# A change to a kernel

A Trainium2 kernel in raw Bass. Each change is traced through the code before it is run; then its result is given, and at the end why.

## The inputs

From the reference program:

~~~python
D_MODEL = 1024
BATCH = 1
SEQ = 512
DEPTH = 2
D_MIX = D_MODEL
N_DIRS = 2
DN_HEADS = 4
DN_DK = 128
DN_DV = 128
DN_KEY = DN_HEADS * DN_DK
DN_VAL = DN_HEADS * DN_DV
DN_CONV = 5
DN_CHUNK = 64
HY_WIDTH = D_MIX - DN_VAL
HY_ORDER = 2
HY_SHORT = 3
HY_EMB = 33
HY_FILTER_HIDDEN = 64
HY_DIRS = 2
HY_FAST_DECAY_PCT = 0.3
HY_SLOW_DECAY_PCT = 1.5
HY_DECAY_TARGET = 1e-2
D_FF = 2816
RMS_EPS = 1e-6
_O_Q = DN_KEY
_O_K = 2 * DN_KEY
_O_V = _O_K + DN_VAL
_O_Z = _O_V + DN_VAL
_O_B = _O_Z + N_DIRS * DN_HEADS
_O_A = _O_B + N_DIRS * DN_HEADS
D_IN = _O_A + 3 * HY_WIDTH
IN_SPLITS = (_O_Q, _O_K, _O_V, _O_Z, _O_B, _O_A)
N_MIXERS = 2
N_ATTN_LAYERS = (DEPTH + 1) // 2
N_POOL_LAYERS = DEPTH // 2
GRID_W = 64
EPS = 1e-6
HEAD_DIM = 64
N_HEADS = D_MODEL // HEAD_DIM
N_KV_HEADS = 4
GQA_GROUP = N_HEADS // N_KV_HEADS
Q_BLOCK = 128
ROPE_THETA = 10000.0
ROPE_PAIRS = HEAD_DIM // 4
QKV_DIM = (N_HEADS + 2 * N_KV_HEADS) * HEAD_DIM
POOL_WINDOWS = (2, 4, 8, 16)
MEM_LEN = 256
def setup_inputs(seed=0):
    out = dict(first_inputs(seed))
    for name, value in second_inputs(seed + 1).items():
        if name != "x":
            out[name + "_2"] = value
    return out
def setup_inputs(seed=0):
    import zlib
    import numpy as np
    out = dict(_drawn_inputs(seed))
    spreads = {}
    factors = {'ffn1_norm': 2.858,
     'dn_norm': 4.247,
     'hy_f_freq': 7.313,
     'hy_norm': 2.939,
     'ffn2_norm': 4.752,
     'attn_norm_2': 5.619,
     'attn_q_gain_2': 8.0,
     'attn_k_gain_2': 8.0,
     'xattn_norm_2': 7.494,
     'mem_norm_2': 5.213,
     'ffn_conv_b_2': 8.218,
     'pool_norm_2': 2.741,
     'pool_scale_2': 2.694,
     'ffn_norm_2': 3.156}
    for name, (base, spread) in spreads.items():
        noise = np.random.default_rng([zlib.crc32(name.encode()), seed]).standard_normal(out[name].shape)
        drawn = base * np.exp(spread * noise) if base else spread * noise
        out[name] = __import__('jax').numpy.asarray(drawn.astype(out[name].dtype))
    for name, factor in factors.items():
        out[name] = (out[name] * factor).astype(out[name].dtype)
    return out
~~~

## The kernel

This version passes the check below. Parts that the changes do not touch are left out, as marked.

~~~python
import math
from contextlib import ExitStack, contextmanager
import numpy as np
import concourse.bass as bass
from concourse import mybir
F32 = mybir.dt.float32
F32R = mybir.dt.float32r
ACT = mybir.ActivationFunctionType
ALU = mybir.AluOpType
AXIS = mybir.AxisListType
P = 128
T = 512
D = 1024
DEPTH = 2
KD = D // P
# ... lines 16 to 18 left out
HEADS = 4
DIRS = 2
DN_CONV = 5
# ... lines 22 to 24 left out
HY_CONV = 3
# ... lines 26 to 28 left out
A_HEADS, A_KV, A_DIM = 16, 4, 64
MEM = 256
MT = MEM // P
X_HEADS, X_DIM = 4, 256
POOL_WINDOWS = (2, 4, 8, 16)
C_FFN1, C_MIX, C_FFN2 = 0, 8, 16
C_DNCONV = 24
C_HYCONV = C_DNCONV + 12 * DN_CONV
C_HYBIAS = C_HYCONV + 12 * HY_CONV
# ... lines 38 to 41 left out
N_COLS = C_DTB + 8
# ... lines 43 to 48 left out
class Stage:
    ended = []
    def __init__(self, nc, name, settle=False):
# ... lines 52 to 58 stand in the diff
        return self
    def sem(self, what):
        if what not in self.made:
            self.made[what] = self.sems.enter_context(self.nc.semaphore(f"{self.name}_{what}"))
        return self.made[what]
    def sb(self, name, shape, dtype=F32):
        return self.ctx.enter_context(self.nc.sbuf_tensor(f"{self.name}_{name}", shape, dtype))
    def __exit__(self, *exc):
        self.block.__exit__(*exc)
        if exc[0] is None:
# ... lines 69 to 81 left out
    def free():
# ... lines 83 to 88 left out
    def sem(self, what):
        return self.stage.sem(self.prefix + what)
class Steps:
    def __init__(self, eng, sem):
        self.eng, self.sem, self.count, self.base = eng, sem, 0, 0
    def then_wait(self, ins):
        ins.then_inc(self.sem, 1)
        self.count += 1
        self.eng.wait_ge(self.sem, self.base + self.count)
    @contextmanager
    def loop(self, i, turns, per_turn):
        before, self.base, self.count = self.base + self.count, self.base + self.count + i * per_turn, 0
        yield
        assert self.count == per_turn, self.count
        self.base, self.count = before + turns * per_turn, 0
# ... lines 104 to 111 left out
UNIT = 2 * KD * P
# ... lines 113 to 116 left out
class Early:
    def __init__(self, nc, ctx, m, name, src, first, slots=(0, 1), kind=None, ahead=AHEAD):
        self.nc, self.m, self.src, self.first, self.slots, self.kind = nc, m, src, first, slots, kind
# ... lines 120 to 123 left out
    def load(self, sp, S, turns=None):
        for slot in self.slots:
            if turns is not None:
                sp.wait_ge(S.sem(f"w_split{slot}"), turns)
            sp.dma_start(self.m.w_raw[:, slot, :], self.src[self.first + slot]).then_inc(self.loaded[slot], 16)
    def load_more(self, sp, S):
        for slot in range(2):
            sp.wait_ge(S.sem("next_split"), slot + 1)
            sp.dma_start(self.m.w_raw[:, slot, :], self.src[self.first + 2 + slot]).then_inc(self.more[slot], 16)
    def split_act(self, act, S, used=None, slot=0):
        if used is not None:
            act.wait_ge(*used)
        act.wait_ge(self.loaded[slot], 16)
        self.nc.scalar.activation(self.m.w_hi[:, slot, :], self.m.w_raw[:, slot, :], ACT.Copy)\
            .then_inc(S.sem("next_hi"), 1)
    def split_dve(self, dve, S, slot=0):
        dve.wait_ge(S.sem("next_hi"), slot + 1)
        self.nc.vector.tensor_tensor(self.m.w_lo[:, slot, :], self.m.w_raw[:, slot, :],
                                     self.m.w_hi[:, slot, :].bitcast(F32), ALU.subtract)\
            .then_inc(S.sem("next_split"), 1)
    def second_act(self, act, S, used=None):
# ... lines 145 to 149 left out
    def products(self, pe, S, mean=None):
        nc, m = self.nc, self.m
        pe.wait_ge(S.sem("next_split"), 1)
        if self.kind == "pairs":
# ... lines 154 to 159 left out
            if mean is None:
                pe.wait_ge(S.sem("squares"), 1)
# ... lines 162 to 164 left out
        elif self.kind == "rows":
# ... lines 166 to 171 left out
            pe.wait_ge(S.sem("squares"), 1)
# ... lines 173 to 175 left out
        elif self.kind == "pool":
# ... lines 177 to 179 left out
            pe.wait_ge(S.sem("squares"), 1)
            token_squares_pe(nc, m, m.ssq, 0)
    def out_products(self, pe, S, slot, j, tiles=range(KD // 2, KD), start=True):
# ... lines 183 to 188 left out
class Ring:
    def __init__(self, S, m, early):
        self.raw, self.hi, self.lo, self.early = m.w_raw, m.w_hi, m.w_lo, early
        for slot in range(2):
# ... lines 193 to 195 left out
    def loads(self, sp, S, src, first, turns, base, width=UNIT):
        with sp.Fori(0, turns) as i:
            for slot in range(2):
                sp.wait_ge(S.sem(f"w_split{slot}"), i + base)
                sp.dma_start(self.raw[:, slot, 0:width], src[first + 2 * i + slot])\
                    .then_inc(S.sem(f"w_loaded{slot}"), 16)
    def begin_act(self, act, nc, S):
        act.sem_inc(S.sem("w_hi0"), 1)
        if self.early.kind is not None:
            act.sem_inc(S.sem("w_hi1"), 1)
# ... lines 206 to 208 left out
    def begin_dve(self, dve, nc, S):
        dve.sem_inc(S.sem("w_split0"), 1)
        if self.early.kind is not None:
            dve.sem_inc(S.sem("w_split1"), 1)
        else:
            self.split_dve(dve, nc, S, 1, 0)
    def split_act(self, act, nc, S, slot, turn, width=UNIT):
        act.wait_ge(S.sem(f"w_loaded{slot}"), 16 * turn)
        nc.scalar.activation(self.hi[:, slot, 0:width], self.raw[:, slot, 0:width], ACT.Copy)\
            .then_inc(S.sem(f"w_hi{slot}"), 1)
    def split_dve(self, dve, nc, S, slot, turn, width=UNIT):
        dve.wait_ge(S.sem(f"w_hi{slot}"), turn + 1)
        nc.vector.tensor_tensor(self.lo[:, slot, 0:width], self.raw[:, slot, 0:width],
                                self.hi[:, slot, 0:width].bitcast(F32), ALU.subtract)\
            .then_inc(S.sem(f"w_split{slot}"), 1)
    def tile(self, slot, n):
        return self.hi[:, slot, n * P:(n + 1) * P], self.lo[:, slot, n * P:(n + 1) * P]
def square_dve(nc, m, steps, d, done=None):
    steps.then_wait(nc.vector.tensor_tensor(m.sq[:, :], m.x[:, d, :], m.x[:, d, :], ALU.mult))
    last = nc.vector.tensor_tensor(m.ssq[:, :], m.ssq[:, :], m.sq[:, :], ALU.add)
    if done is None:
        steps.then_wait(last)
    else:
        last.then_inc(done, 1)
def mean_square(nc, m):
# ... lines 234 to 243 stand in the diff
    steps.then_wait(nc.vector.scalar_tensor_tensor(tmp, square, eps, tmp, op0=ALU.add, op1=ALU.mult))
    steps.then_wait(nc.vector.tensor_scalar(tmp, tmp, -0.5, 1.5, ALU.mult, ALU.add))
    steps.then_wait(nc.vector.tensor_tensor(y, y, tmp, ALU.mult))
def hidden_act(act, nc, m, S, d, gain):
    act.wait_ge(S.sem("x_new"), d + 1)
    nc.scalar.activation(m.h_hi[:, d, :], m.x[:, d, :], ACT.Copy, scale=gain(d)).then_inc(S.sem("next_h_hi"), 1)
# ... lines 250 to 253 left out
def residual_dve(dve, nc, m, S, steps, d, psum, scale, gain, free=None):
    xd = m.x[:, d, :]
    nc.vector.scalar_tensor_tensor(xd, psum, scale, xd, op0=ALU.mult, op1=ALU.add).then_inc(S.sem("x_new"), 1)
    dve.wait_ge(S.sem("x_new"), d + 1)
    if free is not None:
        dve.sem_inc(free, 1)
    if d < KD - 1:
        square_dve(nc, m, steps, d)
    if gain is not None:
        hidden_dve(dve, nc, m, S, d, gain)
    if d == KD - 1:
# ... lines 265 to 272 stand in the diff
                [(j, k) for j in range(2) for k in left]:
            w_hi, w_lo = ring.tile(slot, j * KD + k)
            last = product3(nc, m.bank[bank + 2 * slot + j][:, :], w_hi, w_lo, *x_tiles(k),
                            start=(k == 0 and not begun), stop=(k == left[-1]))
            if k == left[-1]:
                last.then_inc(S.sem(f"w_used{slot}" if j else f"tile_done{slot}"), 1)
        if after is not None:
            after(slot)
def free_banks(dve, S, free="pair_free"):
    for slot in range(2):
        dve.sem_inc(S.sem(f"{free}{slot}"), 1)
def out_stage(nc, m, early, name, w, first, gain, then, renorm=None):
    turns = KD // 4
    with Stage(nc, name) as S:
        ring = Ring(S, m, early)
        @S.block.sync
        def _(sp):
            if early.more is None:
                ring.loads(sp, S, w, first + 2, turns - 1, 1)
            then.load(sp, S, turns)
        @S.block.tensor
        def _(pe):
            if renorm is not None:
                mean_square(nc, m).then_inc(S.sem("mean_square"), 1)
            for i in range(turns):
                pair_pe(pe, nc, m, S, ring, i, 0, lambda k: (m.o_hi[:, k, :], m.o_lo[:, k, :]), bank=OUT_BANK,
                        first=early.kind if i == 0 else None)
            then.products(pe, S)
        @S.block.scalar
        def _(act):
            ring.begin_act(act, nc, S)
# ... lines 304 to 309 stand in the diff
                    if i + 1 < turns:
                        act.wait_ge(S.sem(f"w_used{slot}"), i + 1)
                        ring.split_act(act, nc, S, slot, i + 1)
                    elif slot == 0:
                        then.split_act(act, S, (S.sem("w_used0"), turns))
                    hidden_act(act, nc, m, S, 4 * i + 2 * slot + 1, gain)
            then.second_act(act, S, (S.sem("w_used1"), turns))
        @S.block.vector
        def _(dve):
# ... lines 319 to 323 left out
            for i in range(turns):
                for slot in range(2):
                    for j in range(2):
# ... lines 327 to 330 left out
                        dve.wait_ge(S.sem(f"w_used{slot}" if j else f"tile_done{slot}"), i + 1)
# ... lines 332 to 339 left out
def gated_ffn(nc, m, early, name, w_pair, pair_first, w_down, down_first, scale, own_gain, gain, then, inner=None):
    half = NF // 2
    half_width = half * P
    turns = NF // 2
    sevens = turns - PLAIN
    th, kh, quarter = T // 2, KD // 2, KD // 2 * P
    first, later = slice(0, th), slice(th, T)
    B11, B21, B22, T1, T4, T2, T3 = range(7)
    P1, P2, U2, U3 = range(4)
    with Stage(nc, name) as S:
        ring = Ring(S, m, early)
# ... lines 351 to 380 left out
        def _(sp):
            ring.loads(sp, S, w_pair, pair_first + 2, turns - 1, 1)
            ring.loads(sp, S, w_down, down_first, KD, turns, half_width)
            if then is not None:
                then.load(sp, S, turns + KD)
        @S.block.tensor
        def _(pe):
# ... lines 388 to 398 left out
            def seven(r):
# ... lines 400 to 411 left out
                product(last_one, T3, summed(2)).then_inc(S.sem("w_used0"), 1)
            pair_pe(pe, nc, m, S, ring, 0, 0, h_tile, first="pairs", free="banks_free")
# ... lines 414 to 419 left out
            def down(d, b, i, split=False):
                pe.wait_ge(S.sem(f"down_free{b}"), i + 1)
                for slot in range(2):
                    pe.wait_ge(S.sem(f"w_split{slot}"), d + turns + 1)
# ... lines 424 to 430 left out
                    last.then_inc(S.sem(f"w_used{slot}"), 1)
# ... lines 432 to 440 left out
        def _(pool):
            with pool.Fori(0, sevens) as r:
                pool.wait_ge(S.sem("w_used0"), r + PLAIN)
# ... lines 444 to 458 left out
        def _(act):
# ... lines 460 to 468 left out
            def split_next(slot, i, width):
                act.wait_ge(S.sem(f"w_used{slot}"), i)
                ring.split_act(act, nc, S, slot, i, width)
            def quarters(i, r):
                act.wait_ge(S.sem("w_used0"), r + PLAIN)
# ... lines 474 to 482 left out
            def inside(r, i, width):
# ... lines 484 to 486 left out
                split_next(1, i + 1, width)
# ... lines 488 to 490 left out
                act.wait_ge(S.sem(f"act_raw{f % 2}"), f // 2 + 1)
                nc.scalar.activation(a_hi[:, f, :], a_raw[:, f, :], ACT.Copy).then_inc(S.sem("act_hi"), 1)
# ... lines 493 to 500 stand in the diff
            for n in (0, 1, 3):
                nc.scalar.activation(sum_hi[:, n, :, :], sum_raw[:, n, :, :], ACT.Copy).then_inc(S.sem("sums_hi"), 1)
            for k in range(kh):
                nc.scalar.activation(sum_hi[:, 2, k, :], sum_raw[:, 2, k, :], ACT.Copy, scale=own_gain(k))\
                    .then_inc(S.sem("sums_hi"), 1)
            quarters(PLAIN - 1, 0)
            with act.Fori(0, sevens - 1) as i:
                inside(i, i + (PLAIN - 1), UNIT)
                quarters(i + PLAIN, i + 1)
            inside(sevens - 1, turns - 2, UNIT)
            split_next(0, turns, half_width)
            silu(0, turns - 1)
            for f in range(9):
                act_hi(f)
            silu(1, turns - 1)
# ... lines 516 to 521 stand in the diff
                        act.wait_ge(S.sem(f"w_used{slot}"), d + turns + 1)
                        ring.split_act(act, nc, S, slot, d + turns + 1, half_width)
                    elif slot == 0:
                        then.split_act(act, S, (S.sem("w_used0"), turns + KD))
                hidden_act(act, nc, m, S, d, gain)
                if inner is not None:
                    if d:
                        act.wait_ge(S.sem("inner_summed"), d)
                    nc.scalar.activation(inner_sq, m.x[:, d, :], ACT.Square, scale=inner(d))\
# ... lines 531 to 533 left out
        def _(dve):
            steps = Steps(dve, S.sem("dve_steps"))
            ring.begin_dve(dve, nc, S)
# ... lines 537 to 543 stand in the diff
                    .then_inc(S.sem(f"gate_scaled{slot}"), 1)
            def gated_plain(slot, i):
                dve.wait_ge(S.sem(f"gate_silu{slot}"), i + 1)
                dve.wait_ge(S.sem(f"w_used{slot}"), i + 1)
# ... lines 548 to 550 left out
                dve.sem_inc(S.sem(f"banks_free{slot}"), 1)
            def scaled(r):
                dve.wait_ge(S.sem("w_used0"), r + PLAIN + 1)
# ... lines 554 to 559 left out
                nc.vector.tensor_tensor(gate[:, :], gate[:, :], m.rb[:, :], ALU.mult).then_inc(S.sem("gate_scaled0"), 1)
# ... lines 561 to 594 left out
            def act_rest(f):
                dve.wait_ge(S.sem("act_hi"), f + 1)
# ... lines 597 to 604 stand in the diff
                                                      op0=ALU.mult, op1=ALU.add)
            last.then_inc(S.sem("sums_raw"), 1)
# ... lines 607 to 632 left out
            with dve.Fori(0, sevens - 1) as i:
                inside(i, i + (PLAIN - 1), UNIT)
                quarters(i + 1, lambda: scaled(i), lambda: gated(i))
            inside(sevens - 1, turns - 2, UNIT)
            scaled(sevens - 1)
            ring.split_dve(dve, nc, S, 0, turns, half_width)
# ... lines 639 to 641 left out
            scaled_plain(1, turns - 1)
            gated_plain(1, turns - 1)
# ... lines 644 to 649 stand in the diff
                    ring.split_dve(dve, nc, S, 0, d + turns + 1, half_width)
                else:
                    then.split_dve(dve, S)
                dve.wait_ge(S.sem("w_used1"), d + turns + 1)
                total = (gate[:, :], m.root)[b]
                nc.vector.tensor_tensor(total, m.bank[4 + b][:, :], m.rb[:, :], ALU.mult)\
                    .then_inc(S.sem(f"down_free{b}"), 1)
                dve.wait_ge(S.sem(f"down_free{b}"), d // 2 + 2)
                residual_dve(dve, nc, m, S, steps, d, total, scale, gain)
                if inner is not None:
# ... lines 660 to 669 left out
def conv_ffn(nc, m, early, name, w_pair, pair_first, w_down, down_first, scale, gain, then, conv_column):
    half = NF // 2
    half_width = half * P
    turns = NF // 2
    with Stage(nc, name) as S:
        ring = Ring(S, m, early)
# ... lines 676 to 681 left out
        def _(sp):
            ring.loads(sp, S, w_pair, pair_first + 2, turns - 1, 1)
            ring.loads(sp, S, w_down, down_first, KD, turns, half_width)
            if then is not None:
                then.load(sp, S, turns + KD)
        @S.block.tensor
        def _(pe):
            h_tile = lambda k: (m.h_hi[:, k, :], m.h_lo[:, k, :])
            pair_pe(pe, nc, m, S, ring, 0, 0, h_tile, first="pairs", free="banks_free")
# ... lines 691 to 694 left out
            with pe.Fori(0, KD // 2) as i:
                for b in range(2):
                    pe.wait_ge(S.sem(f"down_free{b}"), i + 1)
                    for slot in range(2):
                        pe.wait_ge(S.sem(f"w_split{slot}"), 2 * i + b + turns + 1)
# ... lines 700 to 707 left out
                        last.then_inc(S.sem(f"w_used{slot}"), 1)
            for slot in range(2):
                pe.wait_ge(S.sem(f"banks_free{slot}"), turns + 1)
            if then is not None:
                then.products(pe, S)
            else:
                pe.wait_ge(S.sem("squares"), 1)
                token_squares_pe(nc, m, m.ssq, 0)
        @S.block.scalar
# ... lines 717 to 724 stand in the diff
                        nc.scalar.activation(conv_s[:, j, :], gate_s[:, j, :], ACT.Identity,
                                             scale=c(1), bias=c(3)).then_inc(S.sem(f"mid_tap{slot}{j}"), 1)
# ... lines 727 to 740 stand in the diff
                        act.wait_ge(S.sem(f"w_used{slot}"), d + turns + 1)
                        ring.split_act(act, nc, S, slot, d + turns + 1, half_width)
                    elif slot == 0 and then is not None:
                        then.split_act(act, S, (S.sem("w_used0"), turns + KD))
                if gain is not None:
                    hidden_act(act, nc, m, S, d, gain)
            if then is not None:
                then.second_act(act, S, (S.sem("w_used1"), turns + KD))
        @S.block.vector
        def _(dve):
            steps = Steps(dve, S.sem("dve_steps"))
            ring.begin_dve(dve, nc, S)
            free_banks(dve, S, "banks_free")
# ... lines 754 to 763 stand in the diff
                        dve.wait_ge(S.sem("act_ready1"), i + 1)
                    for j in range(2):
                        dve.wait_ge(S.sem(f"w_used{slot}" if j else f"tile_done{slot}"), i + 1)
                        nc.vector.tensor_tensor(gate_s[:, j, :], m.bank[2 * slot + j][:, :], m.rb[:, :], ALU.mult)\
                            .then_inc(S.sem(f"scaled{slot}{j}"), 1)
                    dve.wait_ge(S.sem(f"scaled{slot}1"), i + 1)
                    dve.sem_inc(S.sem(f"banks_free{slot}"), 1)
# ... lines 771 to 779 left out
                        else:
                            steps.then_wait(last)
# ... lines 782 to 795 stand in the diff
                    ring.split_dve(dve, nc, S, 0, d + turns + 1, half_width)
                elif then is not None:
                    then.split_dve(dve, S)
                dve.wait_ge(S.sem("w_used1"), d + turns + 1)
                residual_dve(dve, nc, m, S, steps, d, m.bank[4 + b][:, :], scale, gain, S.sem(f"down_free{b}"))
                if d < KD - 1:
                    ring.split_dve(dve, nc, S, 1, d + turns + 1, half_width)
            if then is not None:
# ... lines 804 to 825 left out
def token_root_act(act, nc, m, S):
    nc.scalar.activation(m.rms[:, 0:TT], m.bank[7][:, 0:TT], ACT.Sqrt, bias=m.eps[:, 0:1]).then_inc(S.sem("rms"), 1)
# ... lines 828 to 830 left out
def rows_pe(pe, nc, m, S, ring, turn, banks, x_tile, tiles, waits=None, ahead=0):
    for slot in range(2):
        pe.wait_ge(S.sem(f"w_split{slot}"), turn + 1)
        for t, k4 in [(t, k4) for k4 in range(4) for t in range(tiles)] if slot == 0 else \
                [(t, k4) for t in range(tiles) for k4 in range(4)]:
            k = 4 * slot + k4
            if waits is not None and t == 0:
# ... lines 838 to 848 left out
def attention(nc, m, io, early, gain, out_early, then):
    scale = float(A_DIM) ** -0.5
# ... lines 851 to 864 left out
    with ExitStack() as ctx:
        o_region(nc, ctx, m, "a")
        with Stage(nc, "attn") as S:
# ... lines 868 to 904 left out
            def _(sp):
                sp.dma_start(rope[:, :, :, :], io["c_rope"]).then_inc(S.sem("tables"), 16)
                sp.dma_start(gain_qk[:, :, :, :], io["a_gain"]).then_inc(S.sem("tables"), 16)
                ring.loads(sp, S, io["w_qkv"], 2, 2, 1)
                out_early.load(sp, S, 3)
                for h in range(A_HEADS):
                    slot, loaded = h % 4, S.sem(f"q_c{h % 4}")
                    sp.wait_ge(S.sem("q_moved"), h + 1)
                    if h >= 4:
                        sp.wait_ge(S.sem("scores_t"), TT * (h - 3))
                    sp.dma_start(q_c[0:A_DIM, slot, :].bitcast(F32), q_s[0:A_DIM, h % 4, :].bitcast(F32)).then_inc(loaded, 16)
                    sp.wait_ge(S.sem("c_lo"), h + 1)
                    for part in range(2):
                        sp.dma_start(q_c[A_DIM + part:A_DIM + part + 1, slot, :].bitcast(F32),
                                     c_rows[0:TT, h % 2, part, :].bitcast(F32))\
                            .then_inc(loaded, 16)
            @S.block.tensor
            def _(pe):
# ... lines 923 to 930 left out
                def weights_of(c, slot):
                    pe.wait_ge(S.sem(f"w_split{slot}"), c + 1)
# ... lines 933 to 938 left out
                pe.wait_ge(S.sem("inverted"), 1)
# ... lines 940 to 971 left out
                def turn(h):
                    pe.wait_ge(S.sem("row_lo"), TT * 2 if h < 8 else TT * 3)
                    pe.wait_ge(S.sem("k_moved"), 2 * A_KV)
                    if h >= 1:
                        pe.wait_ge(S.sem("q_moved"), h)
                    for t in range(TT):
                        src = rot[:, h % 2, h // 2, t, :, :].rearrange("p two d -> p (two d)")
                        last = nc.tensor.matmul(m.bank[2][:, t * P:(t + 1) * P], src, ident[:, :], start=True, stop=True)
                    last.then_inc(S.sem("turned"), 1)
# ... lines 981 to 1044 left out
                    nc.scalar.activation(sqs[:, n % 2, 0:w], row_bank(c, t)[:, 0:w], ACT.Square).then_inc(S.sem("squared"), 1)
# ... lines 1046 to 1083 left out
                        act.wait_ge(S.sem("inverted"), 1)
# ... lines 1085 to 1182 left out
                nc.vector.tensor_tensor(square[:, :], outer, outer, ALU.mult).then_inc(S.sem("inverted"), 1)
                dve.wait_ge(S.sem("inverted"), 1)
# ... lines 1185 to 1192 left out
                    dve.wait_ge(S.sem("squared"), n + 1)
# ... lines 1194 to 1311 left out
def cross_attention(nc, m, io, i, early, gain, out_early, then):
    scale = float(X_DIM) ** -0.5
    mem_gain = column2(m, i, C2_MEM)
    H_T = lambda k: (m.h_hi[:, k, :], m.h_lo[:, k, :])
    with ExitStack() as ctx:
# ... lines 1317 to 1324 left out
        with Stage(nc, f"xproj{i}") as S:
# ... lines 1326 to 1343 left out
            def _(sp):
                sp.dma_start(mem[:, :, :], io["mem_t"]).then_inc(S.sem("mem_loaded"), 16)
                ring.loads(sp, S, w, first + 2, 5, 1)
                out_early.load(sp, S, 6)
                out_early.load_more(sp, S)
# ... lines 1349 to 1354 left out
            def value_bank(h, c):
                return m.bank[(0 if h == 2 else 4) + c]
# ... lines 1357 to 1363 stand in the diff
                        last = product3(nc, tile_bank(turn, slot, j)[:, 0:n], w_hi, w_lo, *x_tiles(k),
                                        start=(k == 0), stop=(k == KD - 1))
# ... lines 1366 to 1451 left out
            def _(act):
# ... lines 1453 to 1478 left out
                def split_next(turn, slot):
                    act.wait_ge(S.sem(f"tiles{slot}"), 2 * turn + 2)
                    ring.split_act(act, nc, S, slot, turn + 1)
# ... lines 1482 to 1643 left out
def pool_mixer(nc, m, io, i, early, gain, then):
    scale_column = column2(m, i, C2_SCALE)
    with Stage(nc, "pool") as S:
        for slot in range(2):
# ... lines 1648 to 1652 left out
        def _(sp):
            for g in range(groups):
                sp.dma_start(band[:, g, :, :], io["c_band"][:, g]).then_inc(S.sem(f"band{g}"), 16)
            then.load(sp, S)
        @S.block.tensor
        def _(pe):
# ... lines 1659 to 1661 left out
            def windowed(g):
                pe.wait_ge(S.sem("scaled"), TT * (g + 1))
                pe.wait_ge(S.sem(f"band{g}"), 16)
                for j in range(2):
                    d = 2 * g + j
                    if d >= 3:
                        pe.wait_ge(S.sem("x_new"), d - 2)
# ... lines 1669 to 1675 left out
            def mean_squares(tiles):
                for d in tiles:
                    pe.wait_ge(S.sem("squared"), d + 1)
                    nc.tensor.matmul(m.bank[7][:, :], m.mean[:, :], m.normed[:, d % 2, :], start=(d == 0),
                                     stop=(d == KD - 1)).then_inc(S.sem("summed"), 1)
            pe.sem_inc(S.sem("mapped"), 2)
# ... lines 1682 to 1689 left out
        def _(act):
            token_root_act(act, nc, m, S)
            act.wait_ge(S.sem("inverted"), 1)
            def scaled(g):
                act.wait_ge(S.sem("mapped"), g + 1)
                for t in range(TT):
                    nc.scalar.activation(rows[:, g, t, :], m.bank[2 * (g % 2) + t // 2][:, t % 2 * 2 * P:(t % 2 + 1) * 2 * P],
                                         ACT.Copy, scale=m.rinv[:, t:t + 1]).then_inc(S.sem("scaled"), 1)
            def finish(d):
# ... lines 1699 to 1702 left out
                nc.scalar.activation(m.normed[:, d % 2, :], m.x[:, d, :], ACT.Square).then_inc(S.sem("squared"), 1)
            scaled(0)
            scaled(1)
            for g in range(groups):
                if g + 2 < groups:
                    scaled(g + 2)
                elif g == groups - 2:
                    then.split_act(act, S, (S.sem("mapped"), groups))
# ... lines 1711 to 1713 left out
        @S.block.vector
        def _(dve):
# ... lines 1716 to 1723 stand in the diff
                nc.vector.scalar_tensor_tensor(xd, m.bank[4 + d % 3][:, :], scale_column(d), xd,
                                               op0=ALU.mult, op1=ALU.add).then_inc(S.sem("x_new"), 1)
                dve.wait_ge(S.sem("x_new"), d + 1)
                hidden_dve(dve, nc, m, S, d, gain)
                if d == KD // 2:
                    then.split_dve(dve, S)
            then.second_dve(dve, S)
SINES = (16, 20, 24)
def mixer_in(nc, m, early, io, L, qkv_t, z_t, hy_t, fold, hid, gates, taps):
    first = L * 14
    col = lambda at: m.cols[:, L * N_COLS + at:L * N_COLS + at + 1]
    with Stage(nc, f"mixin{L}") as S:
        ring = Ring(S, m, early)
# ... lines 1737 to 1752 left out
        def _(sp):
            sp.dma_start(ba[:, :], io["w_ba"][L]).then_inc(S.sem("ba_loaded"), 16)
            for dst, src in ((feats[:, :], io["c_feats"]), (w1[:, :], io["hy_f_w1"][L]), (w23[:, :], io["hy_f_w23"][L]),
                             (vec[:, :], io["hy_f_vec"][L])):
                sp.dma_start(dst, src).then_inc(S.sem("net_loaded"), 16)
            sp.dma_start(m.masks[:, :, :, :], io["c_masks"]).then_inc(S.sem("masks"), 16)
            ring.loads(sp, S, io["w_in"], first + 2, 6, 1)
            w, fade = taps
            sp.wait_ge(S.sem("w_split0"), 7)
            for dst, src in ((w[0:HID, 0, :], io["hy_f_wout"][L][0]), (w[HID:P, 0, :], io["hy_f_wout"][L][1]),
                             (w[0:HID, 1, :], io["hy_f_wout"][L][0]), (w[HID:P, 1, :], io["c_back"])):
                sp.dma_start(dst, src).then_inc(S.sem("taps_loaded"), 16)
            sp.wait_ge(S.sem("w_split1"), 7)
            sp.dma_start(fade[:, :, :], io["c_fade"]).then_inc(S.sem("taps_loaded"), 16)
            sp.wait_ge(S.sem("taps_loaded"), 80)
# ... lines 1768 to 1817 left out
        def _(act):
# ... lines 1819 to 1823 left out
            def finish(n):
                if n < 12:
                    act.wait_ge(S.sem("convolved"), n + 1)
                    nc.scalar.activation(qkv_t[:, n, :], mid[:, n % 4, :], ACT.Silu).then_inc(S.sem("qkv_out"), 1)
                    if n < 2 * HEADS:
# ... lines 1829 to 1831 left out
                        nc.scalar.activation(sqs[:, n % 4, :], qkv_t[:, n, :], ACT.Square).then_inc(S.sem("squared"), 1)
# ... lines 1833 to 1844 left out
            for n in range(28):
                turn, slot, j = n // 4, n // 2 % 2, n % 2
                if n < 12:
# ... lines 1848 to 1850 left out
                    nc.scalar.activation(mid[:, n % 4, :], raw[:, n % 2, :], ACT.Copy,
                                         scale=col(C_DNCONV + DN_CONV * n + 2)).then_inc(S.sem("mid_tap"), 1)
                elif n >= 16:
                    h = n - 16
                    act.wait_ge(S.sem("raw"), n + 1)
                    nc.scalar.activation(hy_t[:, h, :], raw[:, n % 2, :], ACT.Identity,
                                         scale=col(C_HYCONV + HY_CONV * h + 1), bias=col(C_HYBIAS + h))\
# ... lines 1858 to 2019 left out
            v.pe.wait_ge(S.sem("squared"), j + 1)
# ... lines 2021 to 2112 left out
        def over(name, shape, base, at=0):
# ... lines 2114 to 2128 left out
        def _(sp):
            sp.dma_start(skip[:, :], io["hy_skip"][L]).then_inc(S.sem("skip_loaded"), 16)
            for i in range(3):
                sp.dma_start(table[:, 2048 * i:2048 * (i + 1)], io["c_dft"][:, 2048 * i:2048 * (i + 1)])\
                    .then_inc(S.sem(f"dft{i}"), 16)
        @S.block.gpsimd
        def _(pool):
            nc.gpsimd.tensor_copy(gates_back[:, :, :], hy_t[:, HYT:3 * HYT, half:T][:, :, ::-1])\
                .then_inc(S.sem("turned_back"), 1)
# ... lines 2138 to 2331 left out
def delta_rule(nc, m, L, z_t, qkv_t, hy_rows, gates, made, then):
    with Stage(nc, f"delta{L}", settle=True) as S:
# ... lines 2334 to 2362 left out
        def sem(what, l):
            return S.sem(f"{what}{l}")
# ... lines 2365 to 2377 left out
        mean, rms, rinv, rtmp = (t[:, 0:2 * HEADS].rearrange("p (c h) -> p c h", h=HEADS)
# ... lines 2379 to 2391 left out
        def _(sp):
            for l in range(DIRS):
                sp.wait_ge(sem("o_done", l), LAST)
                sp.wait_ge(sem("power_made", l), power("x2", LAST))
                sp.wait_ge(sem("p1", l), TT)
            then.load(sp, S)
        @S.block.tensor
        def _(pe):
# ... lines 2400 to 2408 left out
            def turn(bank, src, stop_sem):
                for h in range(HEADS):
                    last = nc.tensor.transpose(bank[:, h * P:(h + 1) * P], src[:, h, :], m.ident[:, :])
                last.then_inc(stop_sem, 1)
            def spread(n):
# ... lines 2414 to 2450 left out
            def squares(n):
# ... lines 2452 to 2463 left out
                    pe.wait_ge(sem("squared", l), n - TT + 3)
# ... lines 2465 to 2592 left out
        def _(act):
# ... lines 2594 to 2637 left out
            def squares(n):
# ... lines 2639 to 2641 left out
                        .then_inc(sem("squared", l), 1)
# ... lines 2643 to 2656 left out
            def root(n):
# ... lines 2658 to 2897 left out
    m.eps = sb("eps", [P, 1])
    m.rms = sb("rms", [P, 16])
    m.rinv = sb("rinv", [P, 16])
    m.rtmp = sb("rtmp", [P, 16])
    m.mem_rinv = sb("mem_rinv", [P, TT])
    m.final = sb("final", [P, 2 * KD])
# ... lines 2904 to 2906 left out
    m.ssq = sb("ssq", [P, T])
    m.sq = sb("sq", [P, T])
    m.rb = sb("rb", [P, T])
    m.diag = sb("diag", [P, TT, P])
    m.root = m.diag[:, :, :].rearrange("p a b -> p (a b)")
    m.ident = sb("ident", [P, P])
    m.ones = sb("ones", [P, P])
# ... lines 2914 to 2933 left out
    m.bank = [ctx.enter_context(nc.psum_tensor(f"bank{b}", [P, T], F32)) for b in range(8)]
# ... lines 2935 to 2942 left out
def begin(nc, m, io, gain, then):
    with Stage(nc, "begin") as S:
        squares = S.sb("squares", [P, KD, T])
        pairs = S.sb("square_pairs", [P, KD // 2, T])
# ... lines 2947 to 2951 left out
        def _(sp):
            src = halves(then.src[then.first])
            sp.dma_start(m.cols[:, 0:KD], io["cols"][:, 0:KD]).then_inc(S.sem("gains"), 16)
            sp.dma_start(m.x[:, 0:2, :], io["x_t"][:, 0:2, :]).then_inc(S.sem("x_loaded0"), 16)
            sp.dma_start(raw[0], src[0]).then_inc(S.sem("w_half0"), 16)
            sp.dma_start(m.x[:, 2:4, :], io["x_t"][:, 2:4, :]).then_inc(S.sem("x_loaded1"), 16)
            sp.dma_start(raw[1], src[1]).then_inc(S.sem("w_half1"), 16)
            for k in range(4, KD, 2):
                sp.dma_start(m.x[:, k:k + 2, :], io["x_t"][:, k:k + 2, :]).then_inc(S.sem(f"x_loaded{k // 2}"), 16)
            sp.dma_start(m.w_raw[:, 1, :], then.src[then.first + 1]).then_inc(then.loaded[1], 16)
            sp.dma_start(m.cols[:, KD:], io["cols"][:, KD:]).then_inc(S.sem("consts"), 16)
            sp.dma_start(m.ident[:, :], io["c_ident"]).then_inc(S.sem("consts"), 16)
            sp.dma_start(m.final[:, :], io["c_final"]).then_inc(S.sem("consts"), 16)
            sp.wait_ge(S.sem("consts"), 48)
        @S.block.tensor
        def _(pe):
            pe.wait_ge(S.sem("mean_made"), 1)
            pe.wait_ge(S.sem("zeros"), 1)
            for _ in range(4):
                nc.tensor.matmul(m.bank[6][:, :], m.mean[:, :], m.ssq[:, :], start=True, stop=True)
            last = nc.tensor.matmul(m.bank[6][:, :], m.mean[:, :], m.ssq[:, :], start=True, stop=True)
            last.then_inc(S.sem("idle_done"), 1)
            then.products(pe, S)
        @S.block.gpsimd
        def _(pool):
            steps = Steps(pool, S.sem("pool_steps"))
            nc.gpsimd.memset(m.eps[:, :], EPS).then_inc(S.sem("eps_made"), 1)
            nc.gpsimd.memset(m.mean[:, :], 1.0 / D).then_inc(S.sem("mean_made"), 1)
            nc.gpsimd.memset(m.ones[:, :], 1.0)
            nc.gpsimd.memset(m.inv_d[:, 0:1], 1.0 / D)
# ... lines 2982 to 2998 stand in the diff
                nc.scalar.activation(m.h_hi[:, k, :], m.x[:, k, :], ACT.Copy, scale=gain(k)).then_inc(S.sem("next_h_hi"), 1)
            def square(k):
                nc.scalar.activation(squares[:, k, :], m.x[:, k, :], ACT.Square).then_inc(S.sem("squared"), 1)
# ... lines 3002 to 3017 left out
        def _(dve):
            steps = Steps(dve, S.sem("dve_steps"))
            nc.vector.memset(m.ssq[:, :], 0.0).then_inc(S.sem("zeros"), 1)
# ... lines 3021 to 3027 left out
            for k in range(2, KD):
                if k == 4:
# ... lines 3030 to 3052 stand in the diff
        def _(pe):
            pe.wait_ge(S.sem("inverse_diag"), 1)
            nc.tensor.matmul(m.bank[0][:, :], m.ones[:, :], m.root, start=True, stop=True).then_inc(S.sem("spread"), 1)
# ... lines 3056 to 3061 stand in the diff
            token_inverse_dve(dve, nc, m, S, steps)
# ... lines 3063 to 3069 stand in the diff
def mixer(nc, m, io, L, early, gain, out_early, then):
# ... lines 3071 to 3098 left out
def program(nc, io, out):
    with ExitStack() as ctx:
        m = persistent(nc, ctx)
        def early(name, w, first, slots=(0, 1), kind=None, ahead=AHEAD):
# ... lines 3103 to 3119 left out
        def conv_column(i):
            base = DEPTH * N_COLS + i * N_COLS2 + C2_CONV
# ... lines 3122 to 3260 left out
~~~

## The check

Each version is built for the chip and then run in the instruction-level simulator with its race detector on. The run must end, and the outputs must be finite and agree with the reference within bounds. A version can fail by a data race, a semaphore race, a deadlock, NaN or inf, wrong values, a read of memory that it has not written, or a refusal by the build. The simulator fills memory that was never written with NaN and refuses most reads of bytes that still belong to an earlier tile. The race detector takes semaphore waits and drains, with what follows from them, as order. Queue order serves between TensorE's matmuls and transposes, except in the row-tile case below; on another engine it does not order a compute instruction's write after an earlier compute instruction's read, whatever the distance. It also counts as data races, when nothing orders them, two engines on one PSUM bank and 32-partition quadrant, reads included; two matmuls from different row tiles of one tiling mode into one bank and quadrant; and two Pool instructions in which different Q7 cores both read or both write the same 16 partitions, the cores being counted from each operand's start partition. A wait on an engine's compute instruction covers its earlier compute instructions. Most reads of SBUF or PSUM bytes last written under another tensor's name are refused, padding included.

## Change 1, to the kernel above

~~~diff
--- before.py
+++ after.py
@@ -52,7 +52,7 @@
         self.nc, self.name, self.settle = nc, name, settle
         self.made = {}
         self.ctx, self.sems = ExitStack(), ExitStack()
-        self.block = nc.Block()
+        self.block = nc.Block(no_gpsimd_drain=True)
     def __enter__(self):
         self.ctx.__enter__()
         self.block.__enter__()
@@ -234,10 +234,11 @@
     return nc.tensor.matmul(m.bank[7][:, :], m.mean[:, :], m.ssq[:, :], start=True, stop=True)
 def root_act(act, nc, m, S):
     nc.scalar.activation(m.root[:, :], m.bank[7][:, :], ACT.Sqrt, bias=m.eps[:, 0:1]).then_inc(S.sem("rms"), 1)
-def inverse_dve(dve, nc, m, S, steps):
+def inverse_dve(dve, nc, m, S, steps, clear=True):
     dve.wait_ge(S.sem("rms"), 1)
     refine_rsqrt(nc, steps, m.rb[:, :], m.root[:, :], m.bank[7][:, :], m.sq[:, :])
-    steps.then_wait(nc.vector.memset(m.ssq[:, :], 0.0))
+    if clear:
+        steps.then_wait(nc.vector.memset(m.ssq[:, :], 0.0))
 def refine_rsqrt(nc, steps, y, root, square, tmp, eps=EPS):
     steps.then_wait(nc.vector.reciprocal(y, root))
     steps.then_wait(nc.vector.tensor_tensor(tmp, y, y, ALU.mult))
@@ -265,8 +266,9 @@
         square_dve(nc, m, steps, d, S.sem("squares"))
 def pair_pe(pe, nc, m, S, ring, i, base, x_tiles, first=None, free="pair_free", after=None, bank=0, slots=(0, 1)):
     for slot in slots:
-        pe.wait_ge(S.sem(f"w_split{slot}"), i + base + 1)
-        pe.wait_ge(S.sem(f"{free}{slot}"), i + base + 1)
+        if first is None:
+            pe.wait_ge(S.sem(f"w_split{slot}"), i + base + 1)
+            pe.wait_ge(S.sem(f"{free}{slot}"), i + base + 1)
         begun = first == "out" or (first == "heads" and slot == 0)
         left = range(KD // 2) if first == "out" else range(HEADS_AHEAD, KD) if begun else range(KD)
         for j, k in [(j, k) for k in range(ring.early.ahead, KD) for j in range(2)] if first == "pairs" and slot == 0 else \
@@ -304,6 +306,8 @@
             if renorm is not None:
                 act.wait_ge(S.sem("mean_square"), 1)
                 root_act(act, nc, m, S)
+            else:
+                nc.scalar.preload_act_table(ACT.Sqrt)
             for i in range(turns):
                 for slot in range(2):
                     hidden_act(act, nc, m, S, 4 * i + 2 * slot, gain)
@@ -493,8 +497,8 @@
             for k in range(kh):
                 nc.scalar.activation(moved[:, k, :], m.x[:, kh + k, later], ACT.Copy, scale=own_gain(kh + k))\
                     .then_inc(S.sem("a22_made"), 1)
+            split_next(0, 1, UNIT)
             silu(0, 0)
-            split_next(0, 1, UNIT)
             silu(1, 0)
             split_next(1, 1, UNIT)
             act.wait_ge(S.sem("sums_raw"), 4)
@@ -516,6 +520,7 @@
             split_next(1, turns, half_width)
             for f in range(9, NF):
                 act_hi(f)
+            nc.scalar.preload_act_table(ACT.Sqrt)
             for d in range(KD):
                 for slot in range(2):
                     if d < KD - 1:
@@ -537,7 +542,7 @@
             free_banks(dve, S, "banks_free")
             for b in range(2):
                 dve.sem_inc(S.sem(f"down_free{b}"), 1)
-            inverse_dve(dve, nc, m, S, steps)
+            inverse_dve(dve, nc, m, S, steps, clear=False)
             def scaled_plain(slot, i):
                 dve.wait_ge(S.sem(f"tile_done{slot}"), i + 1)
                 nc.vector.tensor_tensor(gate[:, :], m.bank[2 * slot][:, :], m.rb[:, :], ALU.mult)\
@@ -597,8 +602,8 @@
                 nc.vector.tensor_tensor(a_lo[:, f, :], a_raw[:, f, :], a_hi[:, f, :].bitcast(F32), ALU.subtract)\
                     .then_inc(S.sem("act_split"), 1)
             scaled_plain(0, 0)
+            ring.split_dve(dve, nc, S, 0, 1)
             gated_plain(0, 0)
-            ring.split_dve(dve, nc, S, 0, 1)
             dve.wait_ge(S.sem("a22_made"), kh)
             for k in range(kh):
                 last = nc.vector.scalar_tensor_tensor(sum_raw[:, 0, k, :], m.x[:, k, later], own_gain(k), moved[:, k, :],
@@ -644,6 +649,7 @@
             ring.split_dve(dve, nc, S, 1, turns, half_width)
             for f in range(9, NF):
                 act_rest(f)
+            steps.then_wait(nc.vector.memset(m.ssq[:, :], 0.0))
             for d in range(KD):
                 b = d % 2
                 if d < KD - 1:
@@ -717,8 +723,11 @@
         def _(act):
             ring.begin_act(act, nc, S)
             root_act(act, nc, m, S)
-            def turn(i, next_width):
+            def turn(i, next_width, split_first=False):
                 for slot in range(2):
+                    if split_first and slot == 0:
+                        act.wait_ge(S.sem("w_used0"), i + 1)
+                        ring.split_act(act, nc, S, 0, i + 1, next_width)
                     for j in range(2):
                         act.wait_ge(S.sem(f"scaled{slot}{j}"), i + 1)
                         c = conv_column(2 * i + slot, j)
@@ -727,14 +736,17 @@
                     act.wait_ge(S.sem(f"gate_conv{slot}"), i + 1)
                     nc.scalar.activation(conv_s[:, 0, :], conv_s[:, 0, :], ACT.Silu)\
                         .then_inc(S.sem(f"gate_silu{slot}"), 1)
-                    act.wait_ge(S.sem(f"w_used{slot}"), i + 1)
-                    ring.split_act(act, nc, S, slot, i + 1, next_width)
+                    if not split_first or slot:
+                        act.wait_ge(S.sem(f"w_used{slot}"), i + 1)
+                        ring.split_act(act, nc, S, slot, i + 1, next_width)
                     act.wait_ge(S.sem(f"act_made{slot}"), i + 1)
                     nc.scalar.activation(a_hi[:, 2 * i + slot, :], gate_s[:, 0, :], ACT.Copy)\
                         .then_inc(S.sem(f"act_hi{slot}"), 1)
-            with act.Fori(0, turns - 1) as i:
-                turn(i, UNIT)
+            turn(0, UNIT, split_first=True)
+            with act.Fori(0, turns - 2) as i:
+                turn(i + 1, UNIT)
             turn(turns - 1, half_width)
+            nc.scalar.preload_act_table(ACT.Sqrt)
             for d in range(KD):
                 for slot in range(2):
                     if d < KD - 1:
@@ -754,10 +766,12 @@
             free_banks(dve, S, "act_ready")
             for b in range(2):
                 dve.sem_inc(S.sem(f"down_free{b}"), 1)
-            inverse_dve(dve, nc, m, S, steps)
-            def turn(i, next_width):
+            inverse_dve(dve, nc, m, S, steps, clear=False)
+            def turn(i, next_width, split_first=False):
                 for slot in range(2):
                     a = 2 * i + slot
+                    if split_first and slot == 0:
+                        ring.split_dve(dve, nc, S, 0, i + 1, next_width)
                     if slot:
                         dve.wait_ge(S.sem("act_ready0"), i + 2)
                     else:
@@ -782,14 +796,17 @@
                     dve.wait_ge(S.sem(f"gate_silu{slot}"), i + 1)
                     nc.vector.tensor_tensor(gate_s[:, 0, :], conv_s[:, 0, :], conv_s[:, 1, :], ALU.mult)\
                         .then_inc(S.sem(f"act_made{slot}"), 1)
-                    ring.split_dve(dve, nc, S, slot, i + 1, next_width)
+                    if not split_first or slot:
+                        ring.split_dve(dve, nc, S, slot, i + 1, next_width)
                     dve.wait_ge(S.sem(f"act_hi{slot}"), i + 1)
                     nc.vector.tensor_tensor(a_lo[:, a, :], gate_s[:, 0, :], a_hi[:, a, :].bitcast(F32),
                                             ALU.subtract).then_inc(S.sem(f"act_ready{slot}"), 1)
-            with dve.Fori(0, turns - 1) as i:
-                with steps.loop(i, turns - 1, 6):
-                    turn(i, UNIT)
+            turn(0, UNIT, split_first=True)
+            with dve.Fori(0, turns - 2) as i:
+                with steps.loop(i, turns - 2, 6):
+                    turn(i + 1, UNIT)
             turn(turns - 1, half_width)
+            steps.then_wait(nc.vector.memset(m.ssq[:, :], 0.0))
             for d in range(KD):
                 b = d % 2
                 if d < KD - 1:
@@ -1357,7 +1374,8 @@
             @S.block.tensor
             def _(pe):
                 def tiles(turn, slot, n, x_tiles, first=False):
-                    pe.wait_ge(S.sem(f"w_split{slot}"), turn + 1)
+                    if turn:
+                        pe.wait_ge(S.sem(f"w_split{slot}"), turn + 1)
                     for j, k in [(j, k) for k in range(AHEAD, KD) for j in range(2)] if first else \
                             [(j, k) for j in range(2) for k in range(KD)]:
                         w_hi, w_lo = ring.tile(slot, j * KD + k)
@@ -1716,8 +1734,8 @@
             steps = Steps(dve, S.sem("dve_steps"))
             dve.wait_ge(S.sem("rms"), 1)
             refine_rsqrt(nc, steps, m.rinv[:, 0:TT], m.rms[:, 0:TT], m.bank[7][:, 0:TT], m.rtmp[:, 0:TT])
-            nc.vector.memset(m.ssq[:, :], 0.0).then_inc(S.sem("inverted"), 1)
-            dve.wait_ge(S.sem("inverted"), 1)
+            dve.sem_inc(S.sem("inverted"), 1)
+            steps.then_wait(nc.vector.memset(m.ssq[:, :], 0.0))
             for d in range(KD):
                 xd = m.x[:, d, :]
                 dve.wait_ge(S.sem("windowed"), d + 1)
@@ -2982,17 +3000,16 @@
             nc.gpsimd.memset(m.inv_d[:, 1:2], 1.0 / P)
             nc.gpsimd.memset(m.inv_d[:, 2:3], 1.0)
             nc.gpsimd.memset(m.inv_d[:, 3:4], 0.0)
-            for k in range(3):
+            for k in range(2):
                 pool.wait_ge(S.sem("squared"), 2 * k + 2)
                 steps.then_wait(nc.gpsimd.tensor_tensor(pairs[:, k, :], squares[:, 2 * k, :], squares[:, 2 * k + 1, :],
                                                         ALU.add))
-                if k == 1:
-                    nc.gpsimd.tensor_tensor(pairs[:, 3, :], pairs[:, 0, :], pairs[:, 1, :], ALU.add)\
-                        .then_inc(S.sem("four_added"), 1)
+            nc.gpsimd.tensor_tensor(pairs[:, 2, :], pairs[:, 0, :], pairs[:, 1, :], ALU.add)\
+                .then_inc(S.sem("four_added"), 1)
         @S.block.scalar
         def _(act):
             act.wait_ge(S.sem("eps_made"), 1)
-            nc.scalar.activation(m.rtmp[:, 0:1], m.eps[:, :], ACT.Copy)
+            nc.scalar.activation(m.rtmp[:, 0:1], m.eps[:, :], ACT.Sqrt)
             def tile(k):
                 if k % 2 == 0:
                     act.wait_ge(S.sem(f"x_loaded{k // 2}"), 16)
@@ -3030,23 +3047,26 @@
                     dve.wait_ge(S.sem("second_half_hi"), 1)
                     weights_rest(1)
                 hidden_dve(dve, nc, m, S, k, gain)
-            dve.wait_ge(S.sem("squared"), KD)
             dve.wait_ge(S.sem("idle_done"), 1)
-            steps.then_wait(nc.vector.tensor_tensor(m.ssq[:, :], squares[:, 6, :], squares[:, 7, :], ALU.add))
+            for k in range(4, KD, 2):
+                dve.wait_ge(S.sem("squared"), k + 2)
+                sum_ = m.ssq[:, :] if k == 4 else m.sq[:, :]
+                steps.then_wait(nc.vector.tensor_tensor(sum_, squares[:, k, :], squares[:, k + 1, :], ALU.add))
+            steps.then_wait(nc.vector.tensor_tensor(m.ssq[:, :], m.ssq[:, :], m.sq[:, :], ALU.add))
             dve.wait_ge(S.sem("four_added"), 1)
-            steps.then_wait(nc.vector.tensor_tensor(m.ssq[:, :], m.ssq[:, :], pairs[:, 3, :], ALU.add))
-            dve.wait_ge(S.sem("pool_steps"), 3)
             nc.vector.tensor_tensor(m.ssq[:, :], m.ssq[:, :], pairs[:, 2, :], ALU.add).then_inc(S.sem("squares"), 1)
             then.second_dve(dve, S)
             dve.wait_ge(S.sem("consts"), 48)
             first = DEPTH * N_COLS + C2_MIX
             nc.vector.tensor_tensor(m.twice[:, :], m.final[:, 0:KD], m.cols[:, first:first + KD], ALU.mult)
+BESIDE = 2
 def final_norm(nc, m, name, which, out):
     with Stage(nc, name, settle=True) as S:
         @S.block.sync
         def _(sp):
-            for k in range(KD):
-                sp.wait_ge(S.sem("x_new"), k + 1)
+            own = KD - BESIDE
+            for k in [*range(own - 2), own, own - 2, own - 1, *range(own + 1, KD)]:
+                sp.wait_ge(*(S.sem("x_new"), k + 1) if k < own else (S.sem("x_beside"), k - own + 1))
                 sp.dma_start(out[:, k, :], m.x[:, k, :]).then_inc(S.sem("stored"), 16)
             sp.wait_ge(S.sem("stored"), 16 * KD)
         @S.block.tensor
@@ -3056,6 +3076,15 @@
         @S.block.scalar
         def _(act):
             token_root_act(act, nc, m, S)
+            act.wait_ge(S.sem("spread"), 1)
+            nc.scalar.activation(m.rb[:, :], m.bank[0][:, :], ACT.Copy).then_inc(S.sem("spread_out"), 1)
+        @S.block.gpsimd
+        def _(pool):
+            pool.wait_ge(S.sem("spread_out"), 1)
+            for k in range(KD - BESIDE, KD):
+                c = which * KD + k
+                nc.gpsimd.scalar_tensor_tensor(m.x[:, k, :], m.x[:, k, :], m.final[:, c:c + 1], m.rb[:, :],
+                                               op0=ALU.mult, op1=ALU.mult).then_inc(S.sem("x_beside"), 1)
         @S.block.vector
         def _(dve):
             steps = Steps(dve, S.sem("dve_steps"))
@@ -3063,7 +3092,7 @@
             nc.vector.tensor_tensor(m.diag[:, :, :], for_heads(m.ident[:, :], TT), over_heads(m.rinv[:, 0:TT], P),
                                     ALU.mult).then_inc(S.sem("inverse_diag"), 1)
             dve.wait_ge(S.sem("spread"), 1)
-            for k in range(KD):
+            for k in range(KD - BESIDE):
                 c = which * KD + k
                 nc.vector.scalar_tensor_tensor(m.x[:, k, :], m.x[:, k, :], m.final[:, c:c + 1], m.bank[0][:, :],
                                                op0=ALU.mult, op1=ALU.mult).then_inc(S.sem("x_new"), 1)
~~~

### Trace

1. The hunks, in order.
 - Stage: `nc.Block(no_gpsimd_drain=True)` replaces `nc.Block()`.
 - `inverse_dve`: gains `clear`, which guards the memset of `m.ssq`.
 - `pair_pe`: the waits on `w_split` and `free` now run only when `first is None`.
 - `out_stage`: Sqrt table preload when `renorm` is None.
 - `gated_ffn`: `split_next(0, 1, UNIT)` precedes `silu(0, 0)`; `ring.split_dve(…, 0, 1)` precedes `gated_plain(0, 0)`; a Sqrt preload; the `m.ssq` memset moves to just before the down loop.
 - `conv_ffn`: turn 0 is peeled with `split_first`; loops shrink to `turns - 2`; preload; moved memset.
 - `cross_attention`: `tiles` waits on `w_split` only for `turn` above 0.
 - `pool_mixer`: `inverted` comes from a `sem_inc` before the memset.
 - `begin`: Pool sums pairs 0 and 1 only, with their sum in `pairs[:, 2, :]`; DVE sums squares 4..7 through `m.ssq` and `m.sq`; the warm-up activation is Sqrt.
 - `final_norm`: tiles 6 and 7 go to Pool through `m.rb`, which ACT copies from `m.bank[0]`; the stores are reordered.

2. Block without the Pool drain: can a Pool write outlive its stage? In `begin` the last Pool instruction increments `four_added`, which DVE awaits. A wait on it covers the earlier memsets of `ones` and `inv_d`. In `final_norm` SP waits on `x_beside` 1 and 2. Pool's last lines in `gated_ffn` are left out, so nothing is claimed there.

3. `pair_pe`, first trip with `first="pairs"`: both slots skip their waits. Is slot 1 split by then? For a non-None kind, `begin_dve` does for slot 1 only `dve.sem_inc(S.sem("w_split1"), 1)`, with no split in this stage. The removed wait of value 1 therefore met a bare increment, and the split itself belongs to the earlier stage's `second_act`/`second_dve`. The `free` wait of value 1 likewise met `free_banks`. If `early.kind` is None in `out_stage`, `first` is None and the waits remain. In `cross_attention`, the `first` form starting at `AHEAD` shows products made earlier, so its turn 0 is of the same sort. The removal takes away no visible producer.

4. `gated_ffn` reorder: does it make a cycle? PE makes `w_used0` = 1 without needing the reordered work. ACT `split_next(0, 1)` waits for `w_used0` ≥ 1 and `w_loaded0` ≥ 16, then raises `w_hi0` from 1 to 2. DVE's `split_dve(0, 1)` waits for `w_hi0` ≥ 2, after `scaled_plain(0, 0)` has issued `gate_scaled0`, which feeds `silu(0, 0)`. DVE's `gated_plain` then waits for `gate_silu0`. The chain runs PE, ACT, DVE, ACT, DVE with no loop back.

5. The `m.ssq` memset moved in `gated_ffn` and `conv_ffn`: the PE read feeds bank 7, then `rms`, which DVE awaited. The first `square_dve` accumulation at d = 0 comes after `steps.then_wait(memset)`. Both orders hold.

6. `conv_ffn`, peeled turn: ACT for i = 0 awaits `w_used0` ≥ 1, splits turn 1 and raises `w_hi0` to 2; DVE's split awaits 2. Slot 1 keeps the old place. The step count: turn 0 makes 6 outside the loop, so `steps.loop` starts from base + 6 and adds `i * 6` over `turns - 2` trips; the loop body runs turns 1 to turns − 2, then `turn(turns - 1, half_width)` follows. On exit the base is `before + (turns - 2) * 6`. Each turn runs once, and the counts agree.

7. `pool_mixer`: `dve.sem_inc` is a sequencer operation and would not by itself show completion. Does it overtake the write of `m.rinv`? The last line of `refine_rsqrt`, `steps.then_wait(nc.vector.tensor_tensor(y, y, tmp, ALU.mult))`, makes DVE wait for that write before the increment. The memset has its own wait. Order is kept.

8. `begin`: Pool awaits `squared` 2 and 4, writes pairs 0 and 1 with a wait each, then writes pairs[2]. DVE awaits 6 and writes `m.ssq` from squares 4 and 5, after `idle_done` has covered PE's read of the zeros. It awaits 8, writes `m.sq` from squares 6 and 7, adds the two, then awaits `four_added` and adds pairs[2]. That is all eight squares, each once, and every in-place step is awaited. The Sqrt of `m.eps` is a finite positive input, awaited through `eps_made`.

9. `final_norm`, store order: own = 6, list 0..3, 6, 4, 5, 7. Waits are `x_new` 1..4, `x_beside` 1, `x_new` 5 and 6, `x_beside` 2. All eight tiles are stored and every value is reached. Pool's operands `m.x`, `m.final` and `m.rb` are SBUF, so the no-PSUM rule for GpSimd is met; `m.rb` is written by ACT and awaited through `spread_out`.

10. `final_norm`, bank 0. PE's matmul into `m.bank[0]` increments `spread` to 1. ACT then runs `act.wait_ge(S.sem("spread"), 1)` and `nc.scalar.activation(m.rb[:, :], m.bank[0][:, :], ACT.Copy)`, reading all 128 partitions. DVE runs `dve.wait_ge(S.sem("spread"), 1)` and, at k = 0, `scalar_tensor_tensor` with `m.bank[0][:, :]` as an input, again all 128 partitions. Is either read held behind the other? The only increment after ACT's read is `spread_out`, and Pool alone awaits it. DVE's increments are `x_new`, awaited by SP. The DVE lines from the `spread` wait to the first read are printed without a gap, and no `spread_out` wait stands there.

11. Both engines are thus released by the same increment and read the same bank and all four quadrants, with six DVE reads against one ACT read. The Trainium skill's PSUM page says that ScalarE and VectorE reading one bank and quadrant at once collide, reads included; the check counts this as a data race. Before the change only DVE read bank 0 after `spread`, so the conflict is new.

12. Weighing: the waits removed from `pair_pe` and `tiles`, the peeled turns and the new sums all close. The unordered ACT and DVE reads of bank 0 in `final_norm` do not, and they hold on every schedule because no edge links them. A build refusal of the Pool `scalar_tensor_tensor` or of `preload_act_table` would come earlier, but nothing visible points to one. The forecast is a data race reported on `m.bank[0]` in the last stage.

Verdict before the run: it fails with a data race (chance of passing: 7 in 100).

### Result

The version was refused by the build.

~~~text
ValueError: I-22731: Engine Pool is invalid for TensorScalarPtr instruction. Must be DVE. A scalar_tensor_tensor runs only on the Vector engine (DVE), and the compiler refuses the program. Use nc.vector.scalar_tensor_tensor
  line 3286, in kernel: program(nc, io, out)
  line 3165, in program: final_norm(nc, m, "norm2", 1, out)
  line 3081, in final_norm: @S.block.gpsimd
  line 3086, in _: nc.gpsimd.scalar_tensor_tensor(m.x[:, k, :], m.x[:, k, :], m.final[:, c:c + 1], m.rb[:, :],
~~~

## Trying a fix

The build refuses a TensorScalarPtr instruction on Pool: `nc.gpsimd.scalar_tensor_tensor` in `final_norm`, which the change added for tiles 6 and 7. Only DVE may run it. Pool can run a plain `tensor_tensor`, as `begin` shows, and the per-partition gain `m.final[:, c:c + 1]` can be applied elsewhere. ACT takes such a column as `scale` and already precedes Pool: scaling tiles 6 and 7 before the copy into `m.rb` lets the wait on `spread_out` cover both. Pool keeps the multiply by `m.rb`. No other `nc.gpsimd.scalar_tensor_tensor` is printed. The refusal also hides the conflict of steps 10 and 11: ACT and DVE read `m.bank[0]` after the same `spread`. DVE must wait for `spread_out`, which follows ACT's read and implies `spread`.

~~~diff
--- before.py
+++ after.py
@@ -3077,4 +3077,7 @@
         def _(act):
             token_root_act(act, nc, m, S)
+            for k in range(KD - BESIDE, KD):
+                c = which * KD + k
+                nc.scalar.activation(m.x[:, k, :], m.x[:, k, :], ACT.Copy, scale=m.final[:, c:c + 1])
             act.wait_ge(S.sem("spread"), 1)
             nc.scalar.activation(m.rb[:, :], m.bank[0][:, :], ACT.Copy).then_inc(S.sem("spread_out"), 1)
@@ -3083,7 +3086,6 @@
             pool.wait_ge(S.sem("spread_out"), 1)
             for k in range(KD - BESIDE, KD):
-                c = which * KD + k
-                nc.gpsimd.scalar_tensor_tensor(m.x[:, k, :], m.x[:, k, :], m.final[:, c:c + 1], m.rb[:, :],
-                                               op0=ALU.mult, op1=ALU.mult).then_inc(S.sem("x_beside"), 1)
+                nc.gpsimd.tensor_tensor(m.x[:, k, :], m.x[:, k, :], m.rb[:, :], ALU.mult)\
+                    .then_inc(S.sem("x_beside"), 1)
         @S.block.vector
         def _(dve):
@@ -3092,5 +3094,5 @@
             nc.vector.tensor_tensor(m.diag[:, :, :], for_heads(m.ident[:, :], TT), over_heads(m.rinv[:, 0:TT], P),
                                     ALU.mult).then_inc(S.sem("inverse_diag"), 1)
-            dve.wait_ge(S.sem("spread"), 1)
+            dve.wait_ge(S.sem("spread_out"), 1)
             for k in range(KD - BESIDE):
                 c = which * KD + k
~~~

Pool now issues only a form that `begin` already uses, and each of tiles 6 and 7 gets gain and inverse root once, in the old order. The wait on `spread_out` orders ACT's gain writes before Pool and its read of bank 0 before DVE's reads. No new cycle arises, since ACT waits only on PE there. The remaining risk is a fault hidden elsewhere in the large change, such as the waits removed from `pair_pe`, where left-out lines matter. Chance of passing: 82 in 100.

The patched version passed the check.

The run confirms that the build accepts the split operation and that the patched version ends with no race reported and values within bounds; it was not run on a chip. It cures the refusal. No run tested the `spread_out` wait on DVE alone, so the need for it is not proven by a run. DVE's reads of `m.bank[0]` may no longer overlap ACT's copy. The try's "DVE must wait for `spread_out`" is stricter than the rule, which asks only that the two engines' reads be ordered, in either direction. The lines left out were not checked by reading; for them the text rests on the run.

## Why change 1 failed

The deciding rule is the build's own: a `scalar_tensor_tensor` belongs to the Vector engine, whatever memory its operands lie in. Before the change `final_norm` had no Pool body and DVE ran that operation for all eight tiles, so the rule was met.

The second rule is the check's: two engines on one PSUM bank and 32-partition quadrant must be ordered, reads included. Before the change DVE alone read `m.bank[0]` after `spread`.

The trace in hindsight. Step 9 stopped short, though what it says of memory and order is true. It took Pool's operands as legal because they are in SBUF, and never asked whether Pool may run the instruction at all. Step 12 then set a build refusal aside with "nothing visible points to one", and so the verdict of a data race named the wrong outcome.

The printed code gave a warning, though not the rule. Every other `scalar_tensor_tensor` shown is on `nc.vector`, while the other Pool compute instructions printed are only `memset`, `tensor_copy` and `tensor_tensor` (the Pool body of `gated_ffn` is mostly left out).

Steps 10 and 11 name a second fault, which the printed lines and the check's PSUM rule support. No run reported it: the build stopped before it could show, and the patched version already orders the two reads.

To carry over. When a change moves work to Pool, check that the engine accepts that instruction kind before checking its operands' memory or their ordering. A `scalar_tensor_tensor` must stay on the Vector engine, and a build refusal comes before any race.
